# A change to a kernel

A Trainium2 kernel in raw Bass. Each change is traced through the code before it is run; then its result is given, and at the end why.

## The inputs

From the reference program:

~~~python
D_MODEL = 1024
BATCH = 1
SEQ = 256
DEPTH = 1
HEAD_DIM = 64
QBLOCK = 128
EPS = 1e-5
SWA_HEADS = 8
SWA_KV_HEADS = 2
SWA_WINDOW = 128
DIFF_HEADS = 4
NSA_HEADS = 8
NSA_KV_HEADS = 2
CMP_BLOCK = 32
CMP_STRIDE = 16
CMP_HIDDEN = 256
SEL_BLOCK = 64
SEL_TOPN = 16
SEL_QCHUNK = 32
NSA_WINDOW = 512
BRANCH_WIDTH = 512
N_BRANCHES = 3
N_EXPERTS = 32
TOP_K = 4
D_EXPERT = D_MODEL
SWIGLU_LIMIT = 7.0
SWIGLU_ALPHA = 1.702
MOE_BLOCK = 128
A_Q = SWA_HEADS * HEAD_DIM
A_KV = SWA_KV_HEADS * HEAD_DIM
B_QK = DIFF_HEADS * 2 * HEAD_DIM
B_V = DIFF_HEADS * 2 * HEAD_DIM
C_Q = NSA_HEADS * HEAD_DIM
C_KV = NSA_KV_HEADS * HEAD_DIM
NSA_GATES = NSA_HEADS * 3
MERGE_GATES = N_BRANCHES * D_MODEL
IN_SPLITS = (A_Q, A_KV, A_KV, B_QK, B_QK, B_V, C_Q, C_KV, C_KV, C_KV, C_KV, C_KV, C_KV, NSA_GATES, MERGE_GATES)
IN_WIDTH = sum(IN_SPLITS)
DEPTH_2 = 2
GRID_W = 64
CTX_LEN = 256
N_MOD = 9
D_FF = 2816
NA_HEADS = 8
NA_HEAD_DIM = 64
NA_WIDTH = NA_HEADS * NA_HEAD_DIM
NA_KH = 8
NA_KW = 16
def setup_inputs(seed=0):
    out = dict(first_inputs(seed))
    for name, value in second_inputs(seed + 1).items():
        if name != "x":
            out[name + "_2"] = value
    return out
def setup_inputs(seed=0):
    import zlib
    import numpy as np
    out = dict(_drawn_inputs(seed))
    spreads = {}
    factors = {'b_in': 3.574,
     'sinks': 7.095,
     'diff_lambda': 5.343,
     'cmp_pos': 5.94,
     'cmp_b1': 8.0,
     'cmp_b2': 8.0,
     'router_b': 3.652,
     'exp_b1': 8.0,
     'exp_b2': 8.0,
     'mod_b_2': 3.183,
     'norm_g_2': 3.962,
     'na_rpb_2': 8.0,
     'final_g_2': 2.865}
    for name, (base, spread) in spreads.items():
        noise = np.random.default_rng([zlib.crc32(name.encode()), seed]).standard_normal(out[name].shape)
        drawn = base * np.exp(spread * noise) if base else spread * noise
        out[name] = jnp.asarray(drawn.astype(out[name].dtype))
    for name, factor in factors.items():
        out[name] = (out[name] * factor).astype(out[name].dtype)
    return out
~~~

## The kernel

This version passes the check below. Parts that the changes do not touch are left out, as marked.

~~~python
from contextlib import ExitStack
import numpy as np
import concourse.bass as bass
from concourse import mybir
ALU = mybir.AluOpType
ACT = mybir.ActivationFunctionType
F32 = mybir.dt.float32
F32R = mybir.dt.float32r
BF16 = mybir.dt.bfloat16
I32 = mybir.dt.int32
AX_X = mybir.AxisListType.X
P = 128
D = 1024
T = 256
DC = D // P
# ... lines 16 to 19 left out
LIMIT, ALPHA = 7.0, 1.702
# ... lines 21 to 41 left out
CAP = 64
# ... lines 43 to 48 left out
COLS_E = N_EXPERTS + 2
# ... lines 50 to 92 left out
MOE_TURNS = [0, "over"] + list(range(1, PAIRS))
# ... lines 94 to 118 left out
        self.place, self.landing, self.before = [], [], []
# ... lines 120 to 125 left out
        self.moe, self.moe_slots, self.ctx_slots, self.moe_uses = {}, {}, {}, [0] * 4
# ... lines 127 to 145 left out
    def unit(self, name, n=1):
        self.units[name] = self.n_units
        self.n_units += n
# ... lines 149 to 155 left out
        self.moe[self.n_units] = (place, self.moe_at // 4 + self.moe_uses[place])
# ... lines 157 to 248 left out
def make_plan():
# ... lines 250 to 365 left out
    after = [MOE_RING[(p.moe_end - p.moe_from + i) % len(MOE_RING)] for i in range(3)]
# ... lines 367 to 371 left out
    for e, (f, _) in enumerate(FFNS):
# ... lines 373 to 383 left out
        if e == 0:
# ... lines 385 to 400 left out
            p.gemm("even_out", "even_w_out", 0, DC, 0, D, 2, first=4, split=True)
        if e == 2:
            p.unit("norm9")
            for n in CONV_ORDER:
                p.gemm(f"conv{n}", "conv_w_in", 0, DC, n * D, D, 2, mods_every=2, mods_end=len(MODS), split=True)
            p.gemm("conv_out", "conv_w_out", 0, DC, 0, D, 2, split=True)
# ... lines 407 to 436 left out
class Steps:
    def __init__(self, eng, sem):
        self.eng, self.sem, self.n, self.per_turn, self.turn, self.first = eng, sem, 0, 0, None, 0
# ... lines 440 to 442 left out
    def settle(self):
        self.eng.wait_ge(self.sem, self.n if self.turn is None else self.turn * self.per_turn + self.n)
# ... lines 445 to 447 left out
    def enter(self, turn, per_turn):
        self.turn, self.per_turn, self.first = turn, per_turn, self.n
    def leave(self, turns):
        assert self.n - self.first == self.per_turn, (self.n - self.first, self.per_turn)
        self.n, self.turn = self.first + turns * self.per_turn, None
def build(nc, ins, out):
    with ExitStack() as ctx:
# ... lines 455 to 457 left out
        def sem(name):
            if name not in sems:
                sems[name] = ctx.enter_context(nc.semaphore(name))
            return sems[name]
        def sb_at(name, shape, dt, offset):
            return nc.alloc_sbuf_tensor_at(name, shape, dt, offset=offset)
# ... lines 464 to 471 left out
        cond_rows = sb("cond_rows", [P, 3, D])
        mod_junk = sb("mod_junk", [P, D], BF16)
# ... lines 474 to 478 left out
        ARENA = 19456
        arena_at = -(-nc.sbuf_base // 32) * 32
        arena = sb("arena", [P, ARENA])
# ... lines 482 to 489 left out
        ident, ones, before = const("ident"), const("ones"), const("before")
        def area(at, *dims):
            n = int(np.prod(dims))
            assert at + n <= ARENA, (at, n)
            v = arena[:, at:at + n]
            if len(dims) == 2:
                v = v.rearrange("p (a b) -> p a b", a=dims[0])
            if len(dims) == 3:
                v = v.rearrange("p (a b c) -> p a b c", a=dims[0], b=dims[1])
            return v
        zT = area(0, 29, T)
        vnat = area(7424, TB, 7 * P)
        alibi_full = area(9216, 1024).bitcast(BF16).rearrange("p (h k) -> p h k", h=8)
        alibi_near = area(10240, 1024).bitcast(BF16).rearrange("p (h k) -> p h k", h=8)
        o_nat = area(13312, TB, 3, 512)
        probs = area(16384, 2, 1024)
        probsT = area(18432, 1024)
        blocks = area(13312, 2, 16 * 32)
        cmpP = area(14336, TB * 8, 16)
        cmpPT = ring[:, RING - 1, :]
        hidden_rows = ring[:, RING - 1, 0:4 * P].rearrange("p (m c) -> p m c", m=2)
        gm = ring[:, RING1:RING, :].rearrange("p s (c t) -> p (s c) t", t=T)
        oT = area(9216, 12, T)
        merged = area(4096, DC, T)
        merge_tmp = area(6144, 4, T)
        cT = area(0, DC, T)
        acc = area(2048, DC, T)
        moe = {}
        at = 4096
        for name, n in (("h_nat", TB * D), ("xg", DC * 2 * CAP), ("hid", DC * 2 * CAP), ("gate", DC * 2 * CAP),
                        ("up", DC * 2 * CAP), ("glu", DC * 2 * CAP), ("gate_rows", D), ("up_rows", D),
                        ("selT", T), ("sel", TB * 2 * CAP), ("selG", TB * 2 * CAP), ("ctx_silu", 2 * T)):
# ... lines 522 to 535 stand in the diff
        hm = area(4096, FC, T)
        rpb = area(15360, TB * 8, T)
        z2q, z2k, z2v, z2u = area(4096, 4, T), area(5120, 4, 2 * T), area(7168, 4, 2 * T), area(9216, 4, T)
        vnat2 = area(10240, 4, 512)
        pool_band = area(12288, TB, 4, T)
        na_probs = area(0, 2, 512), area(14336, 2, 512)
        na_probsT = area(1024, 1024)
        pool_mapped = area(2048, TB, 512)
        na_o = area(3072, TB, 512)
        ctx_scaled = area(CTX_AT, DC, T)
        conv_c, conv_y = area(6144, DC, T), area(8192, DC, T)
        conv_z = area(10240, DC, T + 2)
        h_nat, xg, hid = moe_buf("h_nat", TB), moe_buf("xg", DC), moe_buf("hid", DC)
        sel = moe_buf("sel").rearrange("p (b e s) -> p b e s", b=TB, e=2)
        selG = moe_buf("selG").rearrange("p (b e s) -> p b e s", b=TB, e=2)
# ... lines 551 to 553 left out
        w_low = sb_at("w_low", [P, RING2, SLOT], F32R, ring_at)
        ring_rounded = sb_at("ring_rounded", [P, RING, SLOT], F32R, ring_at)
        w_high = sb_at("w_high", [P, HIGHS, SLOT], F32R, ring_at + 4 * RING2 * SLOT)
        h_low = sb_at("h_low", [P, DC, T], F32R, hT_at)
        ctx_high = sb_at("ctx_high", [P, DC, T], F32R, arena_at)
        ctx_low = sb_at("ctx_low", [P, DC, T], F32R, arena_at + 4 * CTX_AT)
        h_high = sb_at("h_high", [P, DC, T], F32R, arena_at + 4 * 2048)
        h1_high = sb_at("h1_high", [P, DC, T], F32R, arena_at + 4 * 11264)
        merged_high = sb_at("merged_high", [P, DC, T], F32R, arena_at + 4 * 7168)
        merged_low = sb_at("merged_low", [P, DC, T], F32R, arena_at + 4 * 4096)
        cat_high = sb_at("cat_high", [P, DC, T], F32R, arena_at + 4 * 7168)
        cat_low = sb_at("cat_low", [P, DC, T], F32R, arena_at + 4 * 9216)
        y_high = sb_at("y_high", [P, DC, T], F32R, arena_at + 4 * 6144)
        y_low = sb_at("y_low", [P, DC, T], F32R, arena_at + 4 * 8192)
        piece_high = sb_at("piece_high", [P, RING1 - RING_ATT, SLOT], F32R, ring_at + 4 * RING_ATT * SLOT)
        m_low = sb_at("m_low", [P, FC, T], F32R, arena_at + 4 * 4096)
        m_high = sb_at("m_high", [P, FC, T], F32R, arena_at + 4 * (4096 + FC * T))
# ... lines 571 to 576 left out
        def unit(u):
            if u in PLAN.att:
                place = PLAN.att[u][0]
                return psum[:, 1, 512 * (place // 4):512 * (place // 4) + 512] if place in (1, 4) else psum[:, place, :]
            if u in PLAN.moe:
                return psum[:, PLAN.moe[u][0], :]
            return psum[:, u % 4, :]
        def free_sem(u):
            if u in PLAN.moe:
                return psum_free[PLAN.moe[u][0]]
            return att_free[PLAN.att[u][0]] if u in PLAN.att else psum_free[u % 4]
        def open_unit(pe, u):
# ... lines 589 to 594 left out
            elif u in PLAN.moe:
                place, uses = PLAN.moe[u]
# ... lines 597 to 599 left out
        def await_unit(eng, u):
            eng.wait_ge(psum_full, u + 1)
        def await_freed(eng, u):
            if u in PLAN.att:
                place, uses = PLAN.att[u]
                eng.wait_ge(att_free[place], uses + 1)
            elif u in PLAN.moe:
                place, uses = PLAN.moe[u]
                eng.wait_ge(psum_free[place], uses + 1)
            else:
                eng.wait_ge(psum_free[u % 4], u // 4 + 1)
# ... lines 611 to 617 left out
        def slot_ap(s, rows=2, cols=D):
            return ring_or_tokens(PLAN.place[s])[:, 0:rows * cols].rearrange("p (k n) -> p k n", k=rows)
# ... lines 620 to 623 left out
        def early_parts(s, rows, cols):
            return [ring_rounded[:, place, 0:rows * cols].rearrange("p (k n) -> p k n", k=rows)
# ... lines 626 to 638 left out
        def source(entry, busiest=None):
            name, index, k0, rows, c0, cols = entry
            if name in ("exp_w1", "exp_w2"):
                return ins[name][busiest if index == "over" else index][k0].rearrange("p (k n) -> p k n", k=2)
# ... lines 643 to 650 left out
            return t.rearrange("(k p) n -> p k n", p=P)[:, k0:k0 + rows, c0:c0 + cols]
        block = ctx.enter_context(nc.Block())
        class First:
            x = ""
            def __init__(self, n, busiest=None):
                pair = MOE_TURNS[n]
                self.n, self.turn, self.over, self.last = n, n, pair == "over", n + 1 == len(MOE_TURNS)
                self.experts = (busiest, busiest) if self.over else (2 * pair, 2 * pair + 1)
# ... lines 659 to 663 left out
            def unit(self, name):
                return unit(self.u(name))
            def await_unit(self, eng, name):
                await_unit(eng, self.u(name))
            def await_freed(self, eng, name):
                await_freed(eng, self.u(name))
            def open_unit(self, eng, name):
                open_unit(eng, self.u(name))
            def free(self, name):
                return free_sem(self.u(name))
# ... lines 674 to 677 left out
        class Later:
            x, over = "_x", False
# ... lines 680 to 689 left out
            def unit(self, name):
                return psum[:, self.place(name), :]
            def await_unit(self, eng, name):
                eng.wait_ge(full_x, self.full_base + (MU[name] + 1))
            def await_freed(self, eng, name):
                eng.wait_ge(free_x[self.place(name)], self.free_base[self.place(name)] + (self.use(name) + 1))
            def open_unit(self, eng, name):
                eng.wait_ge(free_x[self.place(name)], self.free_base[self.place(name)] + self.use(name))
            def free(self, name):
                return free_x[self.place(name)]
            def slot(self, j):
                return ring[:, j % X_RING, :].rearrange("p (k n) -> p k n", k=2)
            def await_slot(self, eng, j):
                eng.wait_ge(landed_x[j % X_RING], self.turn * (16 * X_USES) + 16 * (j // X_RING + 1))
            def await_used(self, eng, j):
# ... lines 705 to 707 left out
                else:
                    eng.wait_ge(used_x, self.turn * TURN_SIGNALS + (TURN_SIGNALS + n - (TURN_SIGNALS if j < 0 else 0)))
# ... lines 710 to 736 left out
        def _(sp):
# ... lines 738 to 748 left out
            over = MOE_TURNS.index("over")
# ... lines 750 to 769 left out
        def _(act):
# ... lines 771 to 804 left out
            for part, some in enumerate(PAIRS_OF):
                some = slice(some[0], some[-1] + 1)
                act.wait_ge(sem("h0_parts"), part + 1)
                act.activation(h1_high[:, some, :], hT[:, some, :], ACT.Copy).then_inc(sem("h1_high_ready"), 1)
            def early_highs(name, some=slice(0, None)):
                for s in (PLAN.slots[name] if isinstance(PLAN.slots[name], list) else [PLAN.slots[name]])[some]:
# ... lines 811 to 814 left out
                    act.activation(early_parts(s, rows, cols)[0], slot_ap(s, rows, cols), ACT.Copy).then_inc(
# ... lines 816 to 871 left out
            def turned(s):
                kind, blk, g = ATT[s]
                u = U[f"turn{s}"]
                n = 4 * (blk + 1) * P
                await_unit(act, u)
                act.activation(probsT[:, 0:n], unit(u)[:, 0:n], ACT.Copy).then_inc(free_sem(u), 1)
# ... lines 878 to 881 left out
            for n in range(2):
                u = U[f"cmp_turn{n}"]
                await_unit(act, u)
                act.activation(cmpPT[0:NCMP, 1024 * n:1024 * n + 1024], unit(u)[0:NCMP, :], ACT.Copy).then_inc(
                    free_sem(u), 1)
            def high_piece(n):
# ... lines 888 to 893 left out
                act.activation(piece_parts(n)[0], slot_ap(s, DC, 2 * P), ACT.Copy).then_inc(sem("piece_high_ready"), 1)
# ... lines 895 to 897 left out
            for s in range(len(ATT)):
                turned(s)
# ... lines 900 to 910 left out
            for b in (0, 1, 2):
                u = U[f"branch_turn{b}"]
                await_unit(act, u)
                act.activation(oT[:, 4 * b:4 * b + 4, :], unit(u).rearrange("p (c t) -> p c t", c=4),
                               ACT.Copy).then_inc(free_sem(u), 1)
# ... lines 916 to 921 left out
            for part, some in enumerate(PAIRS_OF):
                some = slice(some[0], some[-1] + 1)
                act.wait_ge(sem("merged_whole"), part + 1)
                act.activation(merged_high[:, some, :], merged[:, some, :], ACT.Copy).then_inc(
# ... lines 926 to 937 left out
            for n in range(2):
                u = U["h_turn"] + n
                await_unit(act, u)
                act.activation(h_nat[:, n, :], unit(u)[:, :], ACT.Copy).then_inc(free_sem(u), 1)
# ... lines 942 to 948 left out
            act.activation(gateT[0:N_EXPERTS, :], unit(u)[0:N_EXPERTS, 0:T], ACT.Copy).then_inc(free_sem(u), 1)
            def gated(gate_of, x):
                for b in range(TB):
                    for e in range(2):
                        last = act.activation(selG[:, b, e, :], sel[:, b, e, :], ACT.Copy,
                                              scale=gate_of(580 + COLS_E * b + e))
# ... lines 955 to 957 left out
            def gathered(src, x):
                act.activation(xg.rearrange("p k s -> p (k s)"), src, ACT.Copy).then_inc(sem("xg_ready" + x), 1)
            def experts(c):
                def rows(name, dst, cols=D, scale=1.0):
                    c.await_unit(act, name)
                    act.activation(moe_buf(dst)[:, 0:cols], c.unit(name)[:, 0:cols], ACT.Copy,
                                   scale=scale).then_inc(c.free(name), 1)
                def ctx_rows(which):
# ... lines 966 to 968 left out
                    c.await_unit(act, name)
                    u = c.unit(name)
                    if c.n < CTX_SECOND:
                        if c.n > CTX_FIRST:
                            await_freed(act, U[f"t{c.n - 1}_{name}"])
                        act.activation(moe_buf("ctx_silu", 2)[:, which, :], u[:, 0:T], ACT.Silu).then_inc(
                            sem("ctx_silu"), 1)
                    else:
                        act.activation(ctx_h[:, 2 * (c.n - CTX_SECOND) + which, :], u[:, 0:T], ACT.Copy).then_inc(
                            c.free(name), 1)
# ... lines 979 to 985 stand in the diff
                if not c.x and c.n == 0:
                    u = U["norm4"]
                    await_unit(act, u)
                    act.activation(rstd[:, 1, :], unit(u)[:, 0:T], ACT.Sqrt, scale=1.0 / D,
                                   bias=vec("eps")[:, 1:2]).then_inc(free_sem(u), 1)
                    act.activation(small[:, 463:464], ones[:, 0:1], ACT.Silu)
                ctx_rows(0)
                act.wait_ge(sem("gate_clamped" + c.x), c.turn + 1)
                act.activation(moe_buf("glu", DC), moe_buf("gate", DC), ACT.Silu, scale=ALPHA).then_inc(sem("gate_swish" + c.x), 1)
                rows("up", "up_rows")
                if not c.last:
# ... lines 997 to 1003 stand in the diff
            gathered(unit(U["gather"]), "")
            act.wait_ge(sem("ctx_landed"), 16)
            act.activation(ctx_h, cT, ACT.Square).then_inc(sem("ctx_squares"), 1)
            act.wait_ge(sem("xg_ready"), 1)
            act.sem_inc(free_sem(U["gather"]), 1)
            most = many(act)
            for n in first_turns:
                experts(First(n))
            with act.If(most > CAP):
                act.wait_ge(psum_full, PLAN.after_moe)
# ... lines 1014 to 1026 left out
            def high_parts(until):
                while highs[0] < len(PLAN.split_at) and PLAN.split_at[highs[0]] < until:
# ... lines 1029 to 1031 left out
                    if m < HIGHS:
                        if PLAN.highs_before[m] is None:
# ... lines 1034 to 1039 left out
                    act.activation(high_ap(m, cols), slot_ap(s, 2, cols), ACT.Copy).then_inc(sem("w_high_ready"), 1)
# ... lines 1041 to 1053 left out
            def ffn(e, after_a=None, before_out=None):
# ... lines 1055 to 1067 left out
                for n, (c0, nc_) in enumerate(FFN_PASSES):
                    name = f"ffn{e}_b{n}"
                    high_parts(ahead_of(name))
                    for half in range(2):
# ... lines 1072 to 1074 left out
                        act.activation(m_high[:, c:c + k, :], hm[:, c:c + k, :], ACT.Copy).then_inc(
# ... lines 1076 to 1087 left out
            def projected(name, *parts, early=HIGHS - 1):
                high_parts(ahead_of(name, early))
                for half, (dst, scale) in enumerate(parts):
                    u = U[name] + half
                    await_unit(act, u)
                    act.activation(dst, unit(u).rearrange("p (c t) -> p c t", c=4), ACT.Copy, scale=scale).then_inc(
# ... lines 1094 to 1123 left out
            for n in range(2):
                u = U["na_vturn"] + n
                await_unit(act, u)
                act.activation(vnat2[:, 2 * n:2 * n + 2, :], unit(u).rearrange("p (b c) -> p b c", b=2),
                               ACT.Copy).then_inc(free_sem(u), 1)
            def na_turned(s):
                u = U[f"na_turn{s}"]
                await_unit(act, u)
                act.activation(na_probsT[:, 0:512], unit(u)[:, 0:512], ACT.Copy).then_inc(sem("na_half_turned"), 1)
                act.activation(na_probsT[:, 512:1024], unit(u)[:, 512:1024], ACT.Copy).then_inc(free_sem(u), 1)
            u = U["pool_map"]
            await_unit(act, u)
            act.activation(pool_mapped, unit(u).rearrange("p (b c) -> p b c", b=2), ACT.Copy).then_inc(
                free_sem(u), 1)
            for s in range(len(NA_STEPS)):
# ... lines 1139 to 1141 left out
                if s == POOL_STEP:
                    u = U["pool_out"]
                    await_unit(act, u)
                    for g in range(4):
                        last = act.activation(cat_high[:, g, :], unit(u)[:, g * T:(g + 1) * T], ACT.Copy,
                                              scale=vec("pool_scale")[:, g:g + 1])
# ... lines 1148 to 1151 left out
            act.activation(cat_high[:, 4:8, :], unit(u).rearrange("p (c t) -> p c t", c=4), ACT.Copy).then_inc(
# ... lines 1153 to 1163 left out
            for part, some in enumerate(PAIRS_OF):
                some = slice(some[0], some[-1] + 1)
                act.wait_ge(sem("conv_whole"), part + 1)
                act.activation(y_high[:, some, :], conv_y[:, some, :], ACT.Copy).then_inc(sem("conv_high_ready"), 1)
# ... lines 1168 to 1173 left out
        def _(pe):
            for _ in range(LEAD):
                pe.sem_inc(sem("lead"), 1)
            def gemm(name, k_chunks, n_chunks, operands, parts_ready=None, halves_last=False):
                slots, u0 = PLAN.slots[name], U[name]
                (rhs, c0, n), = operands
                def products(k, js):
                    w = slot_ap(slots[k // 2], 2, n_chunks * P)
                    for j in js:
                        mm = pe.matmul(unit(u0 + j // 4)[:, (j % 4) * T:(j % 4 + 1) * T],
                                       w[:, k % 2, (c0 + j) * P:(c0 + j + 1) * P], rhs(k),
                                       start=(k == 0 and j % 2 == 0), stop=(k == k_chunks - 1),
                                       skip_group_check=True)
# ... lines 1187 to 1212 left out
            def split_gemm(name, k_chunks, n_chunks, high, low, parts_ready=None, halves_last=False, between=None,
# ... lines 1214 to 1221 left out
                def products(k, js, high_first=None):
# ... lines 1223 to 1227 left out
                    def product(j, w, h, first=False, stop=False):
                        return pe.matmul(unit(u0 + j // 4)[:, (j % 4) * T:(j % 4 + 1) * T],
                                         w[:, k % 2, j * P:(j + 1) * P], h[:, k, :], start=first, stop=stop,
                                         skip_group_check=True)
# ... lines 1232 to 1328 left out
            def rounded_rows(u, k, wh, wl):
                for j in range(2):
                    dst, cols = unit(u)[:, j * T:(j + 1) * T], slice(j * P, (j + 1) * P)
                    pe.matmul(dst, wh[:, k, cols], h1_high[:, k, :], start=(k == 0 and j == 0), stop=False,
                              skip_group_check=True)
                    pe.matmul(dst, wh[:, k, cols], h_low[:, k, :], start=False, stop=False, skip_group_check=True)
                    mm = pe.matmul(dst, wl[:, k, cols], h1_high[:, k, :], start=False, stop=(k == DC - 1),
                                   skip_group_check=True)
# ... lines 1337 to 1387 left out
            def scores(s):
                kind, blk, g = ATT[s]
                u = U[f"scores{s}"]
                rows = slice(64 * g, 64 * g + 64)
# ... lines 1392 to 1403 left out
            for b in range(TB):
                for g in range(2):
                    rows = slice(64 * g, 64 * g + 64)
# ... lines 1407 to 1419 left out
            def turn(s):
# ... lines 1421 to 1430 left out
            def apply(s):
                kind, blk, g = ATT[s]
                nb = blk + 1
                await_freed(pe, U[f"turn{s}"])
# ... lines 1435 to 1542 left out
            def gather(u, ks):
                cols = u.rearrange("p (k s) -> p k s", k=DC)
                for k in ks:
                    for b in range(TB):
                        mm = pe.matmul(cols[:, k, :], h_nat[:, b, k * P:(k + 1) * P],
                                       sel[:, b, :, :].rearrange("p e s -> p (e s)"), start=(b == 0 and k % 4 == 0),
                                       stop=(b == TB - 1), skip_group_check=True)
# ... lines 1550 to 1552 left out
            pe.wait_ge(sem("sel_ready"), 1)
            open_unit(pe, U["gather"])
            gather(unit(U["gather"]), range(DC)).then_inc(psum_full, 1)
            def experts(c):
                def rows_gemm(name, x, kps):
                    u, part = c.unit(name), MOE_PARTS.index(name)
                    for kp in kps:
                        slots = [part * PART_SLOTS + 2 * kp + e for e in range(1 if c.over else 2)]
                        for j in slots:
                            c.await_slot(pe, j)
                        for r in range(1 if c.over else 2):
                            for half in range(2):
                                cols = slice(512 * half, 512 * half + 512)
                                for e in range(2):
                                    row, of = (e, slots[0]) if c.over else (r, slots[e])
                                    strip, k = slice(CAP * e, CAP * e + CAP), 2 * kp + row
                                    mm = pe.matmul(u[strip, cols], x[:, k, strip], c.slot(of)[:, row, cols],
                                                   start=(kp == 0 and (c.over or r == 0)),
                                                   stop=(kp == DC // 2 - 1 and (c.over or r == 1)), skip_group_check=True)
# ... lines 1572 to 1576 left out
                def turn_rows(name, of, rows):
                    c.await_freed(pe, of)
                    c.open_unit(pe, name)
                    for k in range(DC):
                        dst, src = c.unit(name)[:, k * P:(k + 1) * P], moe_buf(rows)[:, k * P:(k + 1) * P]
                        if c.over:
                            mm = pe.matmul(dst, src, twin, start=(k % 4 == 0), stop=True, skip_group_check=True)
# ... lines 1584 to 1586 left out
                def selection_turned():
                    pe.wait_ge(sem("selG_ready" + c.x), c.gathers + 1)
                    c.open_unit(pe, "selT")
                    for b in range(TB):
                        mm = pe.transpose(c.unit("selT")[:, b * P:(b + 1) * P],
                                          selG[:, b, :, :].rearrange("p e s -> p (e s)"), ident)
                    mm.then_inc(c.full, 1)
                def result(c):
                    c.await_freed(pe, "down")
                    for k in range(DC):
# ... lines 1597 to 1605 stand in the diff
                    await_freed(pe, U["gate_turn"])
                    pe.wait_ge(sem("b2_landed"), 16)
                    for k in range(DC):
                        name = "result" + "b" * (k // 4)
                        if k % 4 == 0:
                            c.open_unit(pe, name)
                        pe.matmul(c.unit(name)[:, (k % 4) * T:(k % 4 + 1) * T], b2_rows[0:N_EXPERTS, k * P:(k + 1) * P],
                                  gateT[0:N_EXPERTS, :], start=(k % 2 == 0), stop=False, skip_group_check=True)
                def gather_next(half):
                    if half == 0:
                        pe.wait_ge(sem("sel_ready" + c.x), c.gathers + 2)
# ... lines 1617 to 1620 left out
                def gather_taken():
                    pe.wait_ge(sem("xg_ready" + c.x), c.gathers + 2)
                    pe.sem_inc(c.free("gather"), 1)
                def ctx_products(which):
# ... lines 1625 to 1630 left out
                    if c.n < CTX_SECOND:
# ... lines 1632 to 1634 left out
                        for k in range(DC):
                            for a in range(2):
                                mm = pe.matmul(u[:, a * T:(a + 1) * T], w[:, k, a, :], ctx_h[:, k, :],
                                               start=(k == 0 and a == 0), stop=(k == DC - 1), skip_group_check=True)
# ... lines 1639 to 1653 left out
                if not c.x and c.n:
                    before = First(c.n - 1)
                    if before.over:
# ... lines 1657 to 1670 left out
                turn_rows("gate_turn", "gate", "gate_rows")
# ... lines 1672 to 1674 left out
                turn_rows("up_turn", "up", "up_rows")
# ... lines 1676 to 1678 left out
                c.open_unit(pe, "down")
                pe.wait_ge(sem("expert_hidden" + c.x), c.turn + 1)
                rows_gemm("down", hid, range(DC // 2))
# ... lines 1682 to 1688 left out
            with pe.If(most > CAP):
# ... lines 1690 to 1722 left out
            def na_scores(s):
# ... lines 1724 to 1726 left out
                for j in range(2):
                    rows = slice(64 * j, 64 * j + 64)
                    mm = pe.matmul(unit(u)[:, 512 * j:512 * j + 512], z2q[rows, pair, blk * P:(blk + 1) * P],
# ... lines 1730 to 1830 left out
        def _(dve):
# ... lines 1832 to 1837 left out
            def free(ins_, u):
                ins_.then_inc(free_sem(u), 1)
# ... lines 1840 to 1845 left out
            def mod_slot(i):
# ... lines 1847 to 1851 left out
                rows = (0,) if block_ == 1 else (1, 2)[:conds]
# ... lines 1853 to 1908 left out
            def early_lows(name, some=slice(0, None)):
                for s in (PLAN.slots[name] if isinstance(PLAN.slots[name], list) else [PLAN.slots[name]])[some]:
                    _, _, _, rows, _, cols = PLAN.stream[s]
                    dve.wait_ge(sem("early_high_ready"), PLAN.early_no[s] + 1)
                    high, low_ = early_parts(s, rows, cols)
                    dve.tensor_tensor(low_, slot_ap(s, rows, cols), high.bitcast(F32), ALU.subtract).then_inc(
# ... lines 1915 to 1958 left out
            for part, some in enumerate(PAIRS_OF):
                two = slice(some[0], some[-1] + 1)
                dve.wait_ge(sem("h1_high_ready"), part + 1)
                dve.tensor_tensor(h_low[:, two, :], hT[:, two, :], h1_high[:, two, :].bitcast(F32),
                                  ALU.subtract).then_inc(sem("h1_low_ready"), 1)
# ... lines 1964 to 1980 left out
            dve.tensor_reduce(small[:, 410:412], lp[:, 0::2, :], AX_X, ALU.add).then_inc(sem("lambda_dots"), 1)
# ... lines 1982 to 2058 left out
            dve.tensor_tensor(cp, cp, wide(small[:, 360:376], NCMP), ALU.subtract).then_inc(sem("cmp_shifted"), 1)
# ... lines 2060 to 2068 left out
            def low_piece(n):
# ... lines 2070 to 2072 left out
                dve.tensor_tensor(low_, slot_ap(s, DC, 2 * P), high.bitcast(F32), ALU.subtract).then_inc(
# ... lines 2074 to 2156 left out
            def merged_part(part):
                u = U["branch2"] + part // 2
                two, half = slice(2 * part, 2 * part + 2), part % 2
                rows = merge_tmp[:, 2 * half:2 * half + 2, :]
# ... lines 2161 to 2169 left out
                dve.tensor_tensor(merged[:, two, :], merged[:, two, :], rows, ALU.add).then_inc(sem("merged_whole"), 1)
            def merged_low_part(part):
                two = slice(2 * part, 2 * part + 2)
                dve.wait_ge(sem("merged_high_ready"), part + 1)
                dve.tensor_tensor(merged_low[:, two, :], merged[:, two, :], merged_high[:, two, :].bitcast(F32),
                                  ALU.subtract).then_inc(sem("merged_ready"), 1)
# ... lines 2176 to 2224 left out
            free(last, u)
# ... lines 2226 to 2241 left out
            link(dve.tensor_reduce(total, gate.rearrange("p (b e) -> p b e", b=TB), AX_X, ALU.add))
# ... lines 2243 to 2251 left out
            def find_busiest():
                link(dve.scalar_tensor_tensor(key, counts, float(E), iota, ALU.mult, ALU.subtract))
                link(dve.max(key_top, key))
                link(dve.tensor_scalar(busiest, key, key_top[:, 0:1], None, ALU.is_equal))
                free(dve.scalar_tensor_tensor(key, busiest, -float(CAP), counts, ALU.mult, ALU.add), u)
                await_freed(dve, u)
                link(dve.tensor_reduce(small[:, 460:461], key, AX_X, ALU.max))
                link(dve.tensor_tensor(key, busiest, iota, ALU.mult))
                link(dve.tensor_reduce(small[:, 462:463], key, AX_X, ALU.add))
# ... lines 2261 to 2263 left out
                for of in (place2, gate2):
                    link(dve.tensor_tensor(tmp2, both, of[:, :, 0:E], ALU.mult))
                    link(dve.tensor_reduce(of[:, :, E], tmp2, AX_X, ALU.add))
                link(dve.tensor_scalar(place2[:, :, E], place2[:, :, E], -float(CAP), None, ALU.add))
                for of in (place2, gate2):
                    link(dve.tensor_copy(of[:, :, E + 1], of[:, :, E]))
                for e in range(2):
                    last = dve.tensor_tensor(twin[:, CAP * e:CAP * e + CAP], ident[:, 0:CAP], ident[:, CAP:2 * CAP], ALU.add)
                link(last)
            slot_no = const("iota")[:, 0:CAP]
            def select(pair_of, x):
                slots = slot_no[:, None, :].broadcast_to([P, 2, CAP])
                for b in range(TB):
                    of = pair_of(512 + COLS_E * b)[:, :, None].broadcast_to([P, 2, CAP])
                    last = dve.tensor_tensor(sel[:, b, :, :], slots, of, ALU.is_equal)
                last.then_inc(sem("sel_ready" + x), 1)
# ... lines 2280 to 2283 left out
            for name in PLAN.pads:
                u = U[name]
                await_unit(dve, u)
                free(dve.tensor_copy(small[:, 461:462], unit(u)[:, 0:1]), u)
# ... lines 2288 to 2293 left out
            def squared_gains():
# ... lines 2295 to 2299 left out
                for half in range(2):
                    last = dve.tensor_scalar(gains2(half), gains2(half), 1.0 / D, None, ALU.mult)
# ... lines 2302 to 2313 left out
            def experts(c, steps):
                gb, ub, glu, hid_ = [moe_buf(key, DC) for key in ("gate", "up", "glu", "hid")]
                b1 = VEC_AT["exp_b1"][0]
                def biased(dst, name, chunk):
                    c.await_unit(dve, name)
                    rows = c.unit(name).rearrange("p (k s) -> p k s", k=DC)
                    for e in range(2):
                        bias = vecs[:, bass.ds(c.experts[e] * (2 * DC) + (b1 + chunk), DC)]
                        strip = slice(CAP * e, CAP * e + CAP)
                        last = dve.tensor_tensor(dst[:, :, strip], rows[:, :, strip], wide(bias, CAP), ALU.add)
                    last.then_inc(c.free(name), 1)
                    c.await_freed(dve, name)
                def gate_half():
                    biased(gb, "gate_turn", 0)
                    dve.tensor_scalar(gb, gb, LIMIT, None, ALU.min).then_inc(sem("gate_clamped" + c.x), 1)
                def up_half():
                    biased(ub, "up_turn", DC)
                    steps.link(dve.tensor_scalar(ub, ub, LIMIT, -LIMIT, ALU.min, ALU.max))
# ... lines 2332 to 2337 stand in the diff
                        return
                    at = 2 * (c.n - CTX_FIRST) + which
                    dve.wait_ge(sem("ctx_silu"), at + 1)
                    dve.tensor_tensor(ctx_m[:, at, :], c.unit(name)[:, T:2 * T], moe_buf("ctx_silu", 2)[:, which, :],
                                      ALU.mult).then_inc(c.free(name), 1)
                def add_result(c):
                    for half in range(2):
                        name = "result" + "b" * half
                        c.await_unit(dve, name)
                        dst = acc[:, 4 * half:4 * half + 4, :]
                        dve.tensor_tensor(dst, c.unit(name).rearrange("p (k t) -> p k t", k=4), dst, ALU.add).then_inc(
                            c.free(name), 1)
                        c.await_freed(dve, name)
                def add_last():
                    for k in range(DC):
# ... lines 2353 to 2357 left out
                        if k % 4 == 3:
                            last.then_inc(c.free(name), 1)
                if not c.last:
                    dve.wait_ge(sem("xg_ready" + c.x), c.gathers + 1)
                    select(lambda at: small[:, bass.ds(c.columns_next + at, 2)], c.x)
                if not c.x and c.n:
                    add_result(First(c.n - 1))
                if c.last:
                    acc_to_x(steps.link)
                    squared_gains()
                if not c.x and c.n == 0:
                    ctx_normed()
# ... lines 2370 to 2379 stand in the diff
                    add_result(c)
            most = many(dve)
            for n in first_turns:
                experts(First(n, busiest_expert(dve) if MOE_TURNS[n] == "over" else None), steps)
            with dve.If(most > CAP):
                for q in range(4):
                    dve.sem_inc(free_x[q], 1)
                steps_x = Steps(dve, sem("dve_steps_x"))
                for name in ("result", "resultb"):
                    last_turn().await_freed(dve, name)
                dve.memset(acc, 0.0).then_inc(sem("acc_cleared"), 1)
                dve.wait_ge(sem("acc_cleared"), 1)
                dve.scalar_tensor_tensor(place2[:, :, 0:E], busiest[:, None, :].broadcast_to([P, TB, E]), -float(CAP),
                                         place2[:, :, 0:E], ALU.mult, ALU.add).then_inc(sem("busiest_shifted"), 1)
                dve.wait_ge(sem("busiest_shifted"), 1)
                def before_pairs(r):
                    dve.tensor_scalar(place2[:, :, 0:E], place2[:, :, 0:E], -float(CAP), None, ALU.add).then_inc(
# ... lines 2397 to 2399 left out
                def later(c):
                    steps_x.n = 0
                    steps_x.enter(c.turn, 1)
# ... lines 2403 to 2410 left out
            def low_parts(until):
                for s in range(at[0], until):
                    if s in PLAN.split_no:
                        m, cols = PLAN.split_no[s], PLAN.stream[s][5]
                        dve.wait_ge(sem("w_high_ready"), m + 1)
                        dve.tensor_tensor(low_ap(s, cols), slot_ap(s, 2, cols), high_ap(m, cols).bitcast(F32),
                                          ALU.subtract).then_inc(sem("w_split"), 1)
# ... lines 2418 to 2426 left out
            link(dve.tensor_scalar(small[:, 0:T], unit(u)[:, 0:T], 1.0 / D, EPS1, ALU.mult, ALU.add))
            free(dve.scalar_tensor_tensor(rstd[:, 0, :], small[:, 0:T], EPS2, unit(u)[:, 512:512 + T], ALU.mult, ALU.add), u)
# ... lines 2429 to 2435 left out
            def ffn(e, layer, which, after_a=None, between=None):
# ... lines 2437 to 2441 left out
                for n, (c0, nc_) in enumerate(FFN_PASSES):
                    low_parts(ahead_of(f"ffn{e}_b{n}", HIGHS - 1))
                    for half in range(2):
# ... lines 2445 to 2449 left out
                        free(dve.tensor_tensor(dst, chunks(u, k), dst, ALU.mult), u)
                    low_parts(ahead_of(f"ffn{e}_b{n}"))
                    for half in range(2):
# ... lines 2453 to 2455 left out
                        dve.tensor_tensor(m_low[:, c:c + k, :], hm[:, c:c + k, :],
                                          m_high[:, c:c + k, :].bitcast(F32), ALU.subtract).then_inc(
# ... lines 2458 to 2490 left out
            view = area(15360, TB * 8 * ROWS, GRID_W)
            link(dve.tensor_tensor(view, view, mask, ALU.add))
            def na_soft(s):
# ... lines 2494 to 2499 left out
                link(dve.tensor_reduce(stats[:, 0, s, 0:2], sc, AX_X, ALU.max))
# ... lines 2501 to 2570 left out
            def conv_low_part(part):
                two = slice(2 * part, 2 * part + 2)
                dve.wait_ge(sem("conv_high_ready"), part + 1)
                dve.tensor_tensor(y_low[:, two, :], conv_y[:, two, :], y_high[:, two, :].bitcast(F32),
                                  ALU.subtract).then_inc(sem("conv_ready"), 1)
# ... lines 2576 to 2619 left out
def kernel(**inputs):
# ... lines 2621 to 2639 left out
    def rows(v):
        return np.broadcast_to(v.reshape(1, -1), (P, v.size))
# ... lines 2642 to 2693 left out
~~~

## The check

Each version is built for the chip and then run in the instruction-level simulator with its race detector on. The run must end, and the outputs must be finite and agree with the reference within bounds. A version can fail by a data race, a semaphore race, a deadlock, NaN or inf, wrong values, a read of memory that it has not written, or a refusal by the build. The simulator fills memory that was never written with NaN and refuses most reads of bytes that still belong to an earlier tile.

## Change 1, to the kernel above

~~~diff
--- before.py
+++ after.py
@@ -522,14 +522,19 @@
             moe[name] = (at, n)
             at += n
         CTX_AT = 15360
+        TWIN_AT = CTX_AT + DC * T
         assert at <= CTX_AT
         ctx_h = area(CTX_AT, DC, T)
         ctx_m = ring[:, RING1:RING, :].rearrange("p s n -> p (s n)")[:, 0:FC * T].rearrange("p (f t) -> p f t", f=FC)
+        slot_sum, slot_gate = area(TWIN_AT + 2 * CAP, 1), area(TWIN_AT + 2 * CAP + 1, 1)
+        rows_high = sb_at("rows_high", [P, D], F32R, arena_at + 4 * moe["gate_rows"][0])[:, :]
+        rows_low = sb_at("rows_low", [P, D], F32R, arena_at + 4 * moe["up_rows"][0])[:, :]
+        picked = sb_at("picked", [P, T], F32R, arena_at + 4 * moe["selT"][0])[:, :]
         def moe_buf(key, a=None):
             at_, n = moe[key]
             return area(at_, n) if a is None else area(at_, a, n // a)
-        twin = area(CTX_AT + DC * T, 2 * CAP)
-        assert CTX_AT + DC * T + 2 * CAP <= ARENA - T
+        twin = area(TWIN_AT, 2 * CAP)
+        assert TWIN_AT + 2 * CAP + 2 <= ARENA - T
         gateT, b2_rows = area(ARENA - T, T), cond_rows[:, 0, :]
         def gains2(half):
             return rstd[:, :, :].rearrange("p a t -> p (a t)") if half == 0 else mod_junk[:, :].bitcast(F32)
@@ -979,7 +984,7 @@
                 if c.x or c.n != 0:
                     act.activation(small[:, 463:464], ones[:, 0:1], ACT.Silu)
                 rows("gate", "gate_rows")
-                rows("selT", "selT", T)
+                c.await_unit(act, "selT")
                 if not c.last:
                     act.wait_ge(sem("sel_ready" + c.x), c.gathers + 2)
                     gated(lambda at: small[:, bass.ds(c.columns_next + at, 1)], c.x)
@@ -997,7 +1002,10 @@
                     c.await_unit(act, "gather")
                     gathered(c.unit("gather"), c.x)
                 ctx_rows(1)
-                rows("down", "gate_rows", scale=1.0 / ALPHA)
+                c.await_unit(act, "down")
+                act.wait_ge(sem("slots_gated" + c.x), c.turn + 1)
+                act.activation(rows_high, c.unit("down"), ACT.Copy, scale=slot_gate).then_inc(
+                    sem("result_rows" + c.x), 1)
             act.wait_ge(sem("sel_ready"), 1)
             gated(first_gate, "")
             await_unit(act, U["gather"])
@@ -1597,9 +1605,10 @@
                         name = "result" + "b" * (k // 4)
                         if k % 4 == 0 and not c.over:
                             c.open_unit(pe, name)
-                        mm = pe.matmul(c.unit(name)[:, (k % 4) * T:(k % 4 + 1) * T],
-                                       moe_buf("gate_rows")[:, k * P:(k + 1) * P], moe_buf("selT"),
-                                       start=(k % 2 == 0 and not c.over), stop=True, skip_group_check=True)
+                        for some in (rows_high, rows_low):
+                            mm = pe.matmul(c.unit(name)[:, (k % 4) * T:(k % 4 + 1) * T], some[:, k * P:(k + 1) * P], picked,
+                                           start=(k % 2 == 0 and not c.over and some is rows_high), stop=True,
+                                           skip_group_check=True)
                         if k % 4 == 3:
                             mm.then_inc(c.full, 1)
                 def biases(c):
@@ -2332,6 +2341,20 @@
                     dve.wait_ge(sem("gate_swish" + c.x), c.turn + 1)
                     dve.scalar_tensor_tensor(hid_, ub, 1.0, glu, ALU.add, ALU.mult).then_inc(
                         sem("expert_hidden" + c.x), 1)
+                def slots_gated():
+                    c.await_unit(dve, "selT")
+                    turned = c.unit("selT")[:, 0:T]
+                    dve.tensor_scalar(picked, turned, 0.0, None, ALU.is_gt).then_inc(sem("picked_ready" + c.x), 1)
+                    dve.tensor_reduce(slot_sum, turned, AX_X, ALU.add).then_inc(c.free("selT"), 1)
+                    c.await_freed(dve, "selT")
+                    dve.tensor_scalar(slot_gate, slot_sum, 1.0 / ALPHA, None, ALU.mult).then_inc(
+                        sem("slots_gated" + c.x), 1)
+                def low_rows():
+                    c.await_unit(dve, "down")
+                    dve.wait_ge(sem("slots_gated" + c.x), c.turn + 1)
+                    dve.wait_ge(sem("result_rows" + c.x), c.turn + 1)
+                    dve.scalar_tensor_tensor(rows_low, c.unit("down"), slot_gate, rows_high.bitcast(F32), ALU.mult,
+                                             ALU.subtract).then_inc(c.free("down"), 1)
                 def ctx_hidden(which):
                     name = f"ctx{which}"
                     if c.x or f"t{c.n}_{name}" not in U or c.n >= CTX_SECOND:
@@ -2370,10 +2393,12 @@
                 if not c.x and c.n < MOE_MODS // 2:
                     for i in range(2):
                         mod_slot(4 * L1_MODS + 2 * c.n + i)
+                slots_gated()
                 ctx_hidden(0)
                 gate_half()
                 up_half()
                 ctx_hidden(1)
+                low_rows()
                 if c.last:
                     add_last()
                 elif c.x:
~~~

### Trace

1. Hunks in order.
   - Layout: adds `TWIN_AT`, two `[P,1]` columns `slot_sum` and `slot_gate`, and F32R aliases `rows_high` (gate_rows bytes), `rows_low` (up_rows bytes) and `picked` (selT bytes).
   - ACT: the copy of unit `selT` becomes a bare wait.
   - ACT: the `down` copy becomes a write of `rows_high` scaled by `slot_gate`, signalling `result_rows`.
   - PE: `result` does two F32R products per k instead of one fp32 product.
   - DVE: adds `slots_gated` and `low_rows`, which now free PSUM units `selT` and `down`.
   - DVE: calls them before `ctx_hidden(0)` and after `ctx_hidden(1)`.

2. Space and aliases. `TWIN_AT` = 15360 + 2048 = 17408, twin ends at 17536, and the two columns end at 17538, below 19456 - 256 = 19200. The moe buffers run h_nat 4096..6144, then five of 1024 to 11264, gate_rows to 12288, up_rows to 13312, selT to 13568. `rows_high` and `rows_low` are 1024 wide and `picked` is 256 wide, so each alias fits its buffer. The loop that fills `moe` precedes the aliases. `probs` (16384..18432) covered the two new columns earlier, in attention, long before the expert turns. `rpb` (15360..19456) covers them in the second block, together with `ctx_h` and twin.

3. Arithmetic. `selT` in PSUM holds gate × selection, transposed: a slot row has at most one nonzero among 256 tokens. Its sum is the slot's gate, and `picked` is 1 at that token. `rows_high + rows_low` equals `down * gate / ALPHA`, and the product with `picked` gives the old value. An empty slot has gate 0 and contributes 0. A gate that underflowed to 0 would contribute 0 in either form. On the over turn both strips hold the same tokens and partial sums over even and odd rows; the product over 128 slots adds them, as it must.

4. PSUM flags in `result`. T = 256 fp32 columns is 1 KiB, so a bank holds two k. At k = 0 `rows_high` has `start=True` and clears the bank; `rows_low` adds. At k = 1 `start` is False, the bits there are clear, so `rows_high` overwrites and `rows_low` adds. k = 2, 4, 6 open the next banks likewise. On the over turn `biases` opened each bank with `start=(k % 2 == 0)` and both products add. By the Trainium skill's PSUM page, a write without `first_mm` adds where the bit is set and overwrites where it is clear, so the sums hold.

5. Operands. `rows_low` takes `c.unit("down")` from PSUM, `rows_high.bitcast(F32)` from SBUF and a `[P,1]` pointer scalar: one tensor input from PSUM, which the PSUM page permits. Both matmul operands are F32R, and all three are written under an F32R name (ACT Copy, two DVE ops), as `h1_high` and `h_low` are. `slot_gate` as an ACT scale is a legal pointer operand.

6. Does PE read `picked`, `rows_high` and `rows_low` before they land? `c.await_freed(pe, "down")` waits for the increment on `rows_low`. That instruction followed a wait on `result_rows`, so `rows_high` is complete. `picked` is earlier on DVE, whose queue is strict FIFO, and the reduce behind it was itself awaited through `c.await_freed(dve, "selT")`. Nobody printed waits on `picked_ready`; the chain above does not need it.

7. Same-engine reads on DVE. `slot_sum` to `slot_gate`: the await of the freed `selT` stands between, which the Vector page demands for a read after write. `slot_gate` to `rows_low`: `wait_ge(slots_gated, turn + 1)`. Values run 1, 2, 3 with one increment per turn, like `gate_clamped`; the `_x` names count the later turns separately.

8. Overwriting in the next turn. Can DVE write `picked` of turn n while PE still multiplies turn n-1? `add_result(First(c.n - 1))` waits for the result units before `slots_gated`. Can ACT's `rows("up", "up_rows")` overwrite `rows_low` early? ACT first waits `gate_clamped`, made after that `add_result`. In later turns `add_result(c)` ends the turn, and the last first turn has `add_last`. `slot_gate` is rewritten only after `low_rows` saw `result_rows`, hence after ACT's read. `gate_rows` keeps the writer and reader of before.

9. Within a turn, `rows_low` overwrites up_rows after PE's `up_turn` read them: `up_half` awaited `up_turn`. `rows_high` overwrites gate_rows after `down` is full, later on PE than `gate_turn`. ACT's `gated` overwrites `selG` after `c.await_unit(act, "selT")`, so the transposes are done; that retained wait matters. ACT and DVE both read `down`, ordered by `result_rows`, so the bank is not shared at one time. For `selT` only DVE reads.

10. Deadlock through the later frees. DVE stops for `selT` before `gate_half`. Could filling `selT` need `gate_half`? ACT waits `selT` before `ctx_rows(0)`, and DVE's `ctx_hidden(0)`, ahead of `gate_half`, waits that `ctx_silu`. On context turns before `CTX_SECOND` the passing order therefore already had `selT` full before `gate_half`.

11. Could something ahead of `slots_gated` need `selT` freed? `select` waits `xg_ready` from the preceding gather and `add_result` waits the previous result. At n = 0 `ctx_normed()` comes earlier and plausibly needs ACT's `norm4` root; a cycle would need PE's `norm4` unit to wait for the place of `selT`. The places and PE's order there are left out, so no cycle can be shown.

12. The free of `down` now waits for DVE's `low_rows`, after `ctx_hidden(1)`; ACT does `ctx_rows(1)` before `down`, in the same order. `down` itself needs `expert_hidden`, which DVE signals before `low_rows`. PE's `result` comes after, and `add_last` follows `low_rows`, so this closes without a loop.

13. Weighing. No certain fault appears. The riskiest access is PE's F32R read of `picked`, `rows_high` and `rows_low`, closed by `c.await_freed(pe, "down")` on the increment of `rows_low`. The residue is the unseen place of `norm4` relative to `selT`. The forecast is a pass.

Verdict before the run: it passes the check (chance of passing: 77 in 100).

### Result

The version passed the check. It also gave the right result on a Trainium2 chip.

## Why change 1 passed

A near version failed with a data race:

~~~text
RaceCondition: Single-core race (core 0)
WRITE(arena) without proper synchronization with prior op READ(arena) which is PE instruction #1936, but this WRITE is only synchronized with PE instructions through #1935.
Prior Instruction I-5937 :  PE Matmult wait:S[psum_free2]>=25 out=[dt.float32@psum_set+2048:[[4096, 128], [1, 128]]] in=[dt.float32@consts_set+128:[[704, 128], [1, 128]], dt.float32@arena_set+13824:[[19456, 128], [1, 128]]] start_tensor_calc=True stop_tensor_calc=True is_transpose=True tile_size=(128, 128) tile_position=(0, 0) 
[cut]
~~~

From that version to this one:

~~~diff
--- before.py
+++ after.py
@@ -985,4 +985,5 @@
                     act.activation(small[:, 463:464], ones[:, 0:1], ACT.Silu)
                 rows("gate", "gate_rows")
+                c.await_unit(act, "selT")
                 if not c.last:
                     act.wait_ge(sem("sel_ready" + c.x), c.gathers + 2)
~~~

The weakest place is ACT's reuse of `selG`. The change drops `rows("selT", "selT", T)`, whose first line was `c.await_unit(act, name)`, and with it ACT's need to read the unit. `gated` still overwrites `selG[:, b, e, :]` for the next turn, while PE's `pe.transpose` reads this turn's `selG`. The bare `c.await_unit(act, "selT")` keeps the order: `mm.then_inc(c.full, 1)` sits on the last transpose, and the Trainium skill's TensorE page has matmuls complete in program order.

The near version differs by that one line. Its message names the reader: a transpose from arena+13824. By the layout `sel` starts at 13568 and takes 256, so 13824 is `selG` at b = 0; output offset 2048 is place 2 of 1024 columns. The writer is cut off, but is likely ACT's `gated` copy. It was synchronised through PE #1935, one instruction short. The remaining `act.wait_ge(sem("sel_ready" + c.x), c.gathers + 2)` follows DVE's `select`, which says nothing of PE's transposes. The deciding rule, that one engine's write needs proper synchronization with another engine's earlier read of the same bytes, comes from the message.

DVE's own await of `selT` in `slots_gated` orders DVE, and ACT's `gated` waits on nothing made after it.

The trace in hindsight. The forecast was right. Step 9 decided it: it names `gated`, `selG` and the kept wait, which is exactly the line the near version lacks. One sentence of step 8 is false: "`gate_rows` keeps the writer and reader of before" misses a new reader, DVE's `low_rows`, which reads those bytes through `rows_high.bitcast(F32)`. PE's `result` comes after that read, by its wait for the freed `down`. The sentence also leaves unproved that PE issues the previous `result` ahead of the unit that `rows("gate", "gate_rows")` awaits; those PE lines are partly left out. Step 11 also rested on left-out lines, the place of `norm4`. The passing run settles both doubts for the simulator, and the chip run gave the right result.

To carry over. When a copy out of PSUM is removed from an engine's stream, check which later writes on that engine leaned on the copy's wait for buffers the producer reads, as `gated` did for `selG`.
